# A change to a kernel

A Trainium2 kernel in raw Bass. Each change is traced through the code before it is run; then its result is given, and at the end why.

## The inputs

From the reference program:

~~~python
D_MODEL = 1024
BATCH = 1
SEQ = 128
DEPTH = 2
DEC_BATCH = 1
DEC_SEQ = 256
PAST_LEN = 128
GRID_W = 64
MIX_W = D_MODEL
NA_HEADS = 8
NA_HD = MIX_W // 2 // NA_HEADS
NA_W = NA_HEADS * NA_HD
NA_KH = 8
NA_KW = 16
NA_QCB = 16
NA_KCB = 32
CTX_QBLK = 128
GDN_HEADS = 4
GDN_DK = MIX_W // 2 // GDN_HEADS
GDN_DV = GDN_DK
GDN_W = GDN_HEADS * GDN_DV
CONV_K = 5
GDN_CHUNK = 64
ROPE_BASE = 10000.0
N_GROUPS = 4
EXP_PER_GROUP = 4
N_EXPERTS = N_GROUPS * EXP_PER_GROUP
TOP_K = 2
EXPERT_FF = D_MODEL // 2
EPS = 1e-6
N_IN = 3 * NA_W + 4 * GDN_W + 4 * GDN_HEADS
SPLITS = (NA_W, 2 * NA_W, 3 * NA_W, 3 * NA_W + 3 * GDN_W, 3 * NA_W + 4 * GDN_W, 3 * NA_W + 4 * GDN_W + 2 * GDN_HEADS)
kernel_name = "hybrid_na_gdn_hmoe_diffusion_step"
F32 = jnp.float32
~~~

The reference program's inputs, by name, type and shape:

~~~text
x_prompt: float32 [1, 128, 1024]
x_sample: float32 [1, 256, 1024]
c: float32 [1, 1024]
cache_k: float32 [1, 2, 128, 8, 64]
cache_v: float32 [1, 2, 128, 8, 64]
state_ssm: float32 [1, 2, 2, 4, 128, 128]
c_ctx: float32 [1024]
ada_w: float32 [2, 1024, 6144]
ada_b: float32 [2, 6144]
norm1_g: float32 [2, 1024]
norm2_g: float32 [2, 1024]
w_in: float32 [2, 1024, 3600]
w_out: float32 [2, 1024, 1024]
na_qn_g: float32 [2, 64]
na_kn_g: float32 [2, 64]
na_rpb: float32 [2, 8, 15, 31]
gdn_conv_w: float32 [2, 5, 1536]
gdn_a_log: float32 [2, 2, 4]
gdn_dt_bias: float32 [2, 2, 4]
gdn_norm_g: float32 [2, 128]
moe_w_rg: float32 [2, 1024, 4]
moe_b_rg: float32 [2, 4]
moe_w_re: float32 [2, 1024, 16]
moe_b_re: float32 [2, 16]
moe_w1: float32 [2, 16, 1024, 512]
moe_w3: float32 [2, 16, 1024, 512]
moe_w2: float32 [2, 16, 512, 1024]
~~~

## The kernel

This version passes the check below. Parts that the changes do not touch are left out, as marked.

~~~python
from contextlib import ExitStack
import concourse.bass as bass
import numpy as np
from concourse import mybir
ALU = mybir.AluOpType
ACT = mybir.ActivationFunctionType
F32 = mybir.dt.float32
BF16 = mybir.dt.bfloat16
I32 = mybir.dt.int32
U32 = mybir.dt.uint32
AX = mybir.AxisListType.X
P = 128
D = 1024
KC = D // P
CTX, LAT, PAST = 128, 256, 128
TOK = CTX + LAT
TILES = TOK // P
STREAM = [0, 1, 1]
DEPTH = 2
HEADS, HD = 8, 64
GRID_W, ROWS, NA_KW = 64, LAT // 64, 16
RPB_H, RPB_W = 15, 31
GH, GD = 4, 128
CONV = 5
N_IN = 3600
BA = 4 * GH
EXPERTS, GROUPS, PER = 16, 4, 4
FF = 512
EPS = 1e-6
BIG = 1.0e30
SLAB = 4096
N_ADA, N_WIN, N_OUT, N_MOE = 12, 7, 2, 3 * EXPERTS
EARLY = 4
PRE_SLOTS = 5
MOE_SLOTS = [1, 2, 3, 5, 4, 0]
STEP_WEIGHTS = [3.0, 2.0, 1.0] + 12 * [0.8] + [1.0, 1.0]
WEIGHTS = 24 * [0.8] + 3 * STEP_WEIGHTS
POINTS = len(WEIGHTS)
NORM_AT = [2, 9, 16]
CHUNKS = [(0, 0), (1, 2), (2, 1)]
OUTS = [[0], [], [2, 1]]
N_SMALL = 3 * DEPTH + 7
N_SCRAP = 920
LEVELS = 7
# ... lines 45 to 89 left out
def pre_slabs():
    out = []
    for l in range(DEPTH):
        ada = [("ada", l, i) for i in range(EARLY, N_ADA)]
        if l + 1 < DEPTH:
            ada += [("ada", l + 1, i) for i in range(EARLY)]
        first = [("ada", 0, i) for i in range(EARLY)] if l == 0 else []
        out.append(first + [("win", l, j) for j in range(N_WIN)] + ada + [("wout", l, j) for j in range(N_OUT)])
    return out
def mixing_plan(slabs):
# ... lines 100 to 103 left out
    for point in range(POINTS):
        due += share * WEIGHTS[point]
        now = []
        while todo and made < due - 1e-6:
            now.append(todo.pop(0))
            made += 1
# ... lines 110 to 119 left out
    def __init__(self):
        self.seen = {}
    def __call__(self, sem, more=1):
        self.seen[sem.name] = self.seen.get(sem.name, 0) + more
        return self.seen[sem.name]
def over(ap, n):
    return ap.unsqueeze(2).broadcast_to([ap.shape[0], ap.shape[1], n])
def heads(ap, n):
    return ap.unsqueeze(1).broadcast_to([ap.shape[0], n, ap.shape[1]])
def flat(a):
    return a.rearrange("p h n -> p (h n)")
def program(nc, x_prompt, x_sample, c, cache_k, cache_v, state_ssm, c_ctx, ada_w, ada_b, norm1_g,
# ... lines 132 to 134 left out
    OVER = (TOK + CAP - 1) // CAP - 1
    ctx = ExitStack()
    with ctx:
        def sb(name, shape, dt=F32):
            return ctx.enter_context(nc.sbuf_tensor(name, shape, dt))
        def sem(name):
            return ctx.enter_context(nc.semaphore(name))
        bank = [ctx.enter_context(nc.psum_tensor(f"bank{i}", [P, 512], F32)) for i in range(8)]
        tok_dram = nc.dram_tensor("tok_dram", [TOK, D], F32, kind="Internal").ap()
        expert_dram = nc.dram_tensor("expert_dram", [(1 + OVER) * EXPERTS * CAP, D], F32, kind="Internal").ap()
# ... lines 145 to 149 left out
        silu_c = sb("silu_c", [P, 16])
        mods = sb("mod", [P, DEPTH, 48, 2])
        mrow = sb("mrow", [2, 2, 512])
        w_ba = sb("w_ba", [P, DEPTH, KC, BA])
        w_rt = sb("w_rt", [P, DEPTH, KC, GROUPS + EXPERTS])
        b_rt = sb("b_rt", [P, DEPTH, GROUPS + EXPERTS])
        head_g = sb("head_g", [P, DEPTH, 2, HD])
        gdn_g = sb("gdn_g", [P, DEPTH, GD])
        gate_c = sb("gate_c", [P, DEPTH, 2, 8])
        small = sb("small", [P, N_SCRAP])
        idx = sb("idx", [P, EXPERTS], U32)
        idx_now = sb("idx_now", [P, 2], U32)
        idx_row = sb("idx_row", [P, TILES, 2], U32)
        most = sb("most", [1, 1], I32)
        tokid_b = sb("tokid_b", [P, TILES, 2], BF16)
        arena = sb("arena", [P, 19456])
        def tab(name):
            at, shape = where[name]
            size = int(np.prod(shape))
            flat = const[:, at:at + size]
            if len(shape) == 1:
                return flat
            names = "abcd"[:len(shape)]
            return flat.rearrange(f"p ({' '.join(names)}) -> p {' '.join(names)}",
                                  **{k: int(v) for k, v in zip(names, shape)})
        at_now = [0]
        def take(n, reset=None):
            if reset is not None:
                at_now[0] = reset
            at_now[0] += n
            assert at_now[0] <= 19456, at_now[0]
            return arena[:, at_now[0] - n:at_now[0]]
        ident, ones = tab("ident"), tab("ones")
        rows = take(3 * P, 0).rearrange("p (r n) -> p r n", r=3)
        gq = take(3 * 1536, 0).rearrange("p (t s h d) -> p t s h d", t=TILES, s=3, h=GH)
        zg = take(3 * 512).rearrange("p (t n) -> p t n", t=TILES)
        z = take(3 * 512, 6144).rearrange("p (t n) -> p t n", t=TILES)
        v_sb = take(3 * 512).rearrange("p (t n) -> p t n", t=TILES)
        v_past = take(512)
        k_past = take(512)
        qT = take(4 * TOK).rearrange("p (h n) -> p h n", h=4)
        kT = take(4 * 512).rearrange("p (h n) -> p h n", h=4)
        bias = take(2 * 1024).rearrange("p (b h n) -> p b h n", b=2, h=4)
        z_k = take(3 * 512, at_now[0] - 2048).rearrange("p (t n) -> p t n", t=TILES)
        at_now[0] += 512
        scratch = at_now[0]
        sq = take(1024).rearrange("p (b n) -> p b n", b=2)
        take(768)
        p_sb = take(768).rearrange("p (b n) -> p b n", b=2)
        pT = take(768).rearrange("p (b n) -> p b n", b=2)
        o_na = z[:, 0, :]
        SQ0 = scratch
        sq8 = take(1024, scratch).rearrange("p (h n) -> p h n", h=8)
        turn = take(1536, scratch).rearrange("p (b h a n) -> p b h a n", b=3, h=8, a=2)
        diag1 = take(TILES * P, scratch).rearrange("p (t n) -> p t n", t=TILES)
        junk1 = take(512)
        CW = 2 + CTX + 2 + 2 + LAT + 2
        CO = CW - 4
        conv_in = take(2 * CW, scratch + 1024).rearrange("p (b n) -> p b n", b=2)
        conv_acc = take(2 * CO).rearrange("p (b n) -> p b n", b=2)
        take(0, 6144)
        gb = [[take(512).rearrange("p (h n) -> p h n", h=GH) for _ in range(11)] for _ in range(2)]
        state = [take(512).rearrange("p (h n) -> p h n", h=GH) for _ in range(2)]
        o_acc = take(1024).rearrange("p (t n) -> p t n", t=2)
        gate1 = [arena[:, 6144 + 11 * 512 * d + 512:6144 + 11 * 512 * d + 3 * 512] for d in range(2)]
        slot5 = take(SLAB, 0)
        x_e = take(2048).rearrange("p (b n) -> p b n", b=2)
        xT_e = take(2048).rearrange("p (b k n) -> p b k n", b=2, k=KC)
        silu_a = take(1024).rearrange("p (b n) -> p b n", b=2)
        h_e = take(1024).rearrange("p (b n) -> p b n", b=2)
        hT_e = take(1024).rearrange("p (b k n) -> p b k n", b=2, k=4)
        y_e = take(2048).rearrange("p (b n) -> p b n", b=2)
        diag2 = take(TILES * P, at_now[0] - 2048).rearrange("p (t n) -> p t n", t=TILES)
        junk2 = take(512)
        take(2048 - TILES * P - 512)
        sel = take(768).bitcast(BF16).rearrange("p (t e n) -> p t e n", t=TILES, e=4)
        sel = [sel, y_e[:, 1, 0:768].bitcast(BF16).rearrange("p (t e n) -> p t e n", t=TILES, e=4)]
        gate2 = take(2048).rearrange("p (s n) -> p s n", s=2)
        tok_sb = take(3072).rearrange("p (t n) -> p t n", t=TILES)
        y_first = hT[:].rearrange("p k n -> p (k n)").rearrange("p (t n) -> p t n", t=TILES)
        y_second = take(3072, SLAB).rearrange("p (t n) -> p t n", t=TILES)
        at_small = [0]
        def sm(n):
            at_small[0] += n
            assert at_small[0] <= N_SCRAP
            return small[:, at_small[0] - n:at_small[0]]
        def smt(n):
            return sm(TILES * n).rearrange("p (t n) -> p t n", t=TILES)
        ss = sm(2 * TILES).rearrange("p (t n) -> p t n", t=TILES)
        ssum, rstd = sm(TILES), sm(TILES)
        nv, ny, nt = sm(24), sm(24), sm(24)
        hss = sm(16).rearrange("p (b n) -> p b n", b=2)
        hr = sm(16).rearrange("p (b n) -> p b n", b=2)
        ba, beta, decay, ga, gabs, ea = smt(16), smt(8), smt(8), smt(8), smt(8), sm(8)
        qss, qr = smt(8), smt(8)
        neg_max, row_sum = smt(8), smt(8)
        gsum, gexp = [sm(12) for _ in range(2)], [sm(12) for _ in range(2)]
        oss, orr = sm(12).rearrange("p (t n) -> p t n", t=TILES), sm(12).rearrange("p (t n) -> p t n", t=TILES)
        lg, r_exp = smt(20), smt(5)
        m_g, m_1, m_2, t3 = (sm(TILES) for _ in range(4))
        oh_g, oh1, oh2, el = (smt(4) for _ in range(4))
# ... lines 251 to 253 left out
        chosen, place, shifted = smt(16), smt(16), smt(16)
        pair_f, t1 = sm(8), sm(1)
        consts_in, rows_in, weights_in, x_in = map(sem, ("consts_in", "rows_in", "weights_in", "x_in"))
        dve_step, act_step, pool_step = map(sem, ("dve_step", "act_step", "pool_step"))
        for_dve, dve_emptied = sem("for_dve"), sem("dve_emptied")
        ada_full, ada_taken = sem("ada_full"), sem("ada_taken")
        sq_ready, combine_a, combine_b, combine_c = map(sem, ("sq_ready", "combine_a", "combine_b", "combine_c"))
# ... lines 261 to 263 left out
        silu_c_ready = sem("silu_c_ready")
        ss_ready = sem("ss_ready")
        scale_ready = sem("scale_ready")
        x_half = sem("x_half")
# ... lines 268 to 306 left out
        def expert_sems(tag):
            names = ("step", "gathering", "sel", "list_full", "list_taken", "idx_copied", "transposed", "xT", "a_full", "b_full",
                     "silu", "h", "hTp", "hT", "y_full", "y")
            s = {k: sem(f"{tag}_{k}") for k in names}
            s["gathered"] = [sem(f"{tag}_gathered{b}") for b in range(2)]
            s["y_stored"] = [sem(f"{tag}_y_stored{b}") for b in range(2)]
            return s
        es = expert_sems("moe")
        spare = [expert_sems(f"over{l}") for l in range(DEPTH)]
        spare_in = [[sem(f"over{l}_in{i}") for i in range(6)] for l in range(DEPTH)]
        def slot(s):
            return ring[:, s, :] if s < PRE_SLOTS else slot5
        def wide(s):
            return slot(s).rearrange("p (k n) -> p k n", k=KC)
        PRE = pre_slabs()
# ... lines 322 to 327 left out
        def arrived(eng, *name):
            eng.wait_ge(slab_in[pre_slot[name]], 16 * pre_turn[name])
        def store_debug(eng, name, ap):
            if debug and name in debug:
                eng.dma_start(debug[name], ap).then_inc(out_stored, 16)
        slab_job = {}
# ... lines 334 to 336 left out
        def _(pe):
            n = Counts()
            jobs = {"dve": 0, "act": 0, "ada": 0}
            def dve_bank(*name):
                b = jobs["dve"]
                jobs["dve"] += 1
                job[name] = b + 1
                if b >= 3:
                    pe.wait_ge(dve_emptied, b - 2)
                return bank[b % 3]
            def act_bank(*name):
                b = jobs["act"]
                jobs["act"] += 1
                job[name] = b + 1
                if b >= 3:
                    pe.wait_ge(act_emptied, b - 2)
                return bank[4 + b % 3]
            def mm(out, lhsT, rhs, start=True, stop=True):
                return nc.tensor.matmul(out, lhsT, rhs, start=start, stop=stop)
            def tr(out, src, rows_=P):
                return nc.tensor.transpose(out, src, ident[0:rows_, 0:rows_])
            def tr4(b, src):
                for q in range(4):
                    last = tr(b[:, q * P:(q + 1) * P], src[:, q * P:(q + 1) * P])
                return last
# ... lines 362 to 368 left out
            def ada_product(slab, k):
                if k == 0:
                    arrived(pe, *slab)
                    if jobs["ada"]:
                        pe.wait_ge(ada_taken, jobs["ada"])
                last = mm(bank[3][0:2, :], silu_c[:, k:16:8], wide(pre_slot[slab])[:, k, :], k == 0, k == KC - 1)
                if k == KC - 1:
                    last.then_inc(ada_full, 1)
                    jobs["ada"] += 1
                    slab_job[slab] = ("ada", jobs["ada"])
            def ada_cols(slab):
                no = slab_job[slab][1]
                pe.wait_ge(ada_taken, no)
                b = dve_bank("mod_col", *slab)
                for q in range(4):
                    last = tr(b[:, 2 * q:2 * q + 2], mrow[:, (no - 1) % 2, q * P:(q + 1) * P], 2)
                last.then_inc(for_dve, 1)
# ... lines 386 to 390 left out
            ada_cols(("ada", 0, EARLY - 1))
            for l in range(DEPTH):
                plan = mixing_plan([name for name in PRE[l][EARLY if l == 0 else 0:] if name[0] == "ada"])
                def point(p):
                    products, _, cols_ = plan[p]
                    for slab in cols_:
                        ada_cols(slab)
                    for slab, k in products:
                        ada_product(slab, k)
                def gate_rows(which):
                    for s in range(2):
                        for half in range(2):
                            c0 = (2, 5)[which - 1] * KC + 4 * half
                            b = act_bank("gate", l, which, s, half)
                            for q in range(4):
                                last = mm(b[:, q * P:(q + 1) * P], mods[:, l, c0 + q, s:s + 1].broadcast_to([P, P]), ident)
                            last.then_inc(for_act, 1)
                def transposed_norm(which, t0=0, t1=TILES):
                    for t in range(t0, t1):
                        pe.wait_ge(scale_ready, n(scale_ready))
                        for half in range(2):
                            if half:
                                b = act_bank("norm", l, which, t, half)
                            else:
                                b = dve_bank("norm", l, which, t, half)
                            for q in range(4):
                                c0 = (4 * half + q) * P
                                last = mm(b[:, q * P:(q + 1) * P], x[:, t, c0:c0 + P], (diag1, diag2)[which - 1][:, t, :])
                            last.then_inc(for_act if half else for_dve, 1)
                def tile_in(which, t):
                    pe.wait_ge(dve_emptied, job["norm", l, which, t, 0])
                    pe.wait_ge(act_emptied, job["norm", l, which, t, 1])
                transposed_norm(1)
                def token_major(i, t):
                    w = wide(pre_slot["win", l, i])
                    b = act_bank("win", l, i, t)
                    for k in range(KC):
                        last = mm(b[:], hT[:, k, t * P:(t + 1) * P], w[:, k, :], k == 0, k == KC - 1)
                    last.then_inc(for_act, 1)
                    slab_job["win", l, i] = ("act", jobs["act"])
# ... lines 431 to 443 left out
                def conv_cols(f):
                    pe.wait_ge(silu_ready, n(silu_ready))
                    b = act_bank("conv_back", l, f)
                    off = (0, CTX + 4, CTX + 4 + P)
                    for t in range(TILES):
                        last = tr(b[:, t * P:(t + 1) * P], conv_acc[:, f % 2, off[t]:off[t] + P])
                    last.then_inc(for_act, 1)
# ... lines 451 to 475 left out
                def score(u):
                    t, h = units[u]
                    half = slice(64 * (h % 2), 64 * (h % 2) + 64)
                    keys = slice(0, P) if t == 0 else slice(P, 512)
                    b = act_bank("score", l, u)
                    last = mm(b[:, 0:keys.stop - keys.start], qT[half, h // 2, t * P:(t + 1) * P],
                              kT[half, h // 2, keys], True, t == 0)
                    if t:
                        pe.wait_ge(bias_ready, 4 * l + 2 * (t - 1) + h // 4 + 1)
                        last = mm(b[:, 0:LAT], tab("flip"), bias[:, h // 4, h % 4, :], False, True)
                    last.then_inc(for_act, 1)
                def probs_cols(u):
                    t, h = units[u]
                    pe.wait_ge(act_emptied, job["score", l, u])
                    b = act_bank("probs", l, u)
                    for q in range(1 if t == 0 else 3):
                        last = tr(b[:, q * P:(q + 1) * P], p_sb[:, u % 2, q * P:(q + 1) * P])
                    last.then_inc(for_act, 1)
                def weigh(u):
                    t, h = units[u]
                    pe.wait_ge(act_emptied, job["probs", l, u])
                    if h == 0 and (t or l):
                        pe.wait_ge(o_na_ready, 3 * l + t)
                    values = [v_sb[:, 0, :]] if t == 0 else [v_sb[:, 1, :], v_sb[:, 2, :], v_past]
                    for q, v in enumerate(values):
                        last = mm(bank[7][:, h * HD:(h + 1) * HD], pT[:, u % 2, q * P:(q + 1) * P],
                                  v[:, h * HD:(h + 1) * HD], q == 0, q == len(values) - 1)
                    last.then_inc(pv_done, 1)
                def mixed_cols(ready, src, *name):
                    pe.wait_ge(ready, n(ready))
                    tr4(act_bank(*name), src).then_inc(for_act, 1)
# ... lines 507 to 509 left out
                for u in range(len(units)):
                    probs_cols(u)
                    if u > 2 and u % 8 == 2:
                        mixed_cols(o_na_ready, o_na, "o_na", l, u // 8 - 1)
                    if u:
# ... lines 515 to 637 left out
                def logits(t):
                    tile_in(2, t)
                    for k in range(KC):
                        last = mm(bank[3][:, t * 20:(t + 1) * 20], hT[:, k, t * P:(t + 1) * P], w_rt[:, l, k, :],
                                  k == 0, k == KC - 1)
                    last.then_inc(logits_full, 1)
# ... lines 644 to 662 left out
                def lists(s, first):
                    for group in range(4):
                        g = first // 4 + group
                        pe.wait_ge(s["sel"], g + 1)
                        if g >= 2:
                            pe.wait_ge(s["list_taken"], g - 1)
                        for e in range(4):
                            for t in range(TILES):
                                last = mm(bank[6 + group % 2][:, 2 * e:2 * e + 2], sel[group % 2][:, t, e, :], tokid_b[:, t, :],
                                          t == 0, t == TILES - 1)
                        last.then_inc(s["list_full"], 1)
                def run_experts(s, slab_sems, first):
                    def tokens(j, pair):
                        pe.wait_ge(s["gathered"][j], 16 * (pair + 1))
                        for half in range(2):
                            tr4(bank[half], x_e[:, j, half * 512:(half + 1) * 512]).then_inc(s["transposed"], 1)
                    def step(e, j, pair, kind=""):
# ... lines 680 to 695 left out
                        if kind != "first":
                            down(e - 1, 1 - j, pair + (j - 1), kind == "second" and first == 0)
                    def h_cols(e, j):
                        pe.wait_ge(s["h"], e + 1)
                        tr4(bank[0], h_e[:, j, :]).then_inc(s["hTp"], 1)
                    def down(e, j, pair, first_ever=False):
                        w2 = slot(MOE_SLOTS[3 * j + 2]).rearrange("p (k n) -> p k n", k=4)
                        pe.wait_ge(slab_sems[3 * j + 2], 16 * (pair + 1))
                        for half in range(2):
                            if not first_ever:
                                pe.wait_ge(s["y"], e * 2 + half - 1)
                            for k in range(4):
                                last = mm(bank[6 + half][:], hT_e[:, j, k, :], w2[:, k, half * 512:(half + 1) * 512],
                                          k == 0, k == 3)
                            last.then_inc(s["y_full"], 1)
# ... lines 711 to 734 left out
        def _(sp):
# ... lines 736 to 743 left out
            def expert_slabs(i, l):
                for j in range(2):
                    e = l * EXPERTS + 2 * i + j
                    yield moe_w1.rearrange("l e (k p) n -> p (l e) k n", p=P)[:, bass.ds(e, 1)]
                    yield moe_w3.rearrange("l e (k p) n -> p (l e) k n", p=P)[:, bass.ds(e, 1)]
                    yield moe_w2.rearrange("l e (k p) n -> p (l e) k n", p=P)[:, bass.ds(e, 1)]
            def put(s, src, done):
                dst = slot(s).rearrange("p (o k n) -> p o k n", o=1, k=src.shape[2])
                sp.dma_start(dst, src).then_inc(done, 16)
            def slab_done(name):
                who, no = slab_job[name]
                sp.wait_ge({"dve": for_dve, "act": for_act, "ada": ada_full}[who], no)
            def moe_done(s, m, e):
                e = e + m // 3
                if m % 3 == 2:
                    sp.wait_ge(s["y_full"], e * 2 + 2)
                else:
                    sp.wait_ge(s["a_full"] if m % 3 == 0 else s["b_full"], e + 1)
            def store_y(s, e, rel, j, offset):
                sp.wait_ge(s["y"], e * 2 + 2)
                dst = expert_dram.rearrange("(e r) n -> r e n", r=CAP)[:, bass.ds(rel + offset * EXPERTS, 1)]
                sp.dma_start(dst, y_e[0:CAP, j, :].unsqueeze(1)).then_inc(s["y_stored"][j], 16)
            for l in range(DEPTH):
                for i, name in enumerate(PRE[l]):
                    if l and i == 0:
                        sp.wait_ge(y_in[TILES - 1], 32 * l)
                    s = pre_slot[name]
# ... lines 771 to 816 left out
            for t in range(TILES):
                sp.wait_ge(x_ready, TILES * (2 * DEPTH - 1) + t + 1)
                dst = y_prompt[0] if t == 0 else y_sample[0, (t - 1) * P:t * P]
                sp.dma_start(dst, x[:, t, :]).then_inc(out_stored, 16)
            sp.wait_ge(out_stored, 16 * (TILES + len(debug or ())))
            sp.wait_ge(kv_stored, 32 * DEPTH)
            sp.wait_ge(state_out, 32 * DEPTH)
            for b in range(2):
                sp.wait_ge(es["y_stored"][b], 16 * DEPTH * EXPERTS // 2)
        @block.scalar
        def _(act):
            n = Counts()
            def filled(*name):
                act.wait_ge(for_act, job[name])
                return bank[4 + (job[name] - 1) % 3]
            def link(ins):
                ins.then_inc(act_step, 1)
                act.wait_ge(act_step, n(act_step))
            def f(out, in_, func=ACT.Copy, **kw):
                return nc.scalar.activation(out, in_, func, **kw)
            act.dma_start(x[:, 0, :], x_prompt[0]).then_inc(x_in, 16)
            act.dma_start(x[:, 1:3, :], x_sample.rearrange("b (t p) n -> p (b t) n", p=P)).then_inc(x_in, 16)
            for l in range(DEPTH):
                act.dma_start(w_ba[:, l], w_in[l].rearrange("(k p) n -> p k n", p=P)[:, :, N_IN - BA:N_IN]).then_inc(weights_in, 16)
                act.dma_start(w_rt[:, l, :, 0:4], moe_w_rg[l].rearrange("(k p) n -> p k n", p=P)).then_inc(weights_in, 16)
# ... lines 842 to 852 left out
            def squares(l, which, t, half):
                if n.seen.get(ss_ready.name):
                    act.wait_ge(ss_ready, n.seen[ss_ready.name])
                n(ss_ready)
                f((junk1, junk2)[which - 1], x[:, t, half * 512:(half + 1) * 512], ACT.Square,
                  accum_out=ss[:, t, half:half + 1]).then_inc(ss_ready, 1)
            def modulated(l, which, t):
                shift, scale = ((0, 1), (3, 4))[which - 1]
                b = filled("norm", l, which, t, 1)
                for q in range(4):
                    k, s = 4 + q, STREAM[t]
                    last = f(hT[:, k, t * P:(t + 1) * P], b[:, q * P:(q + 1) * P], ACT.Identity,
                             scale=mods[:, l, scale * KC + k, s:s + 1], bias=mods[:, l, shift * KC + k, s:s + 1])
                last.then_inc(act_emptied, 1)
            def gate_rows(l, which):
                for s in range(2):
                    dst = gate1[s] if which == 1 else gate2[:, s, :]
                    for half in range(2):
                        b = filled("gate", l, which, s, half)
                        f(dst[:, half * 512:(half + 1) * 512], b[:]).then_inc(act_emptied, 1)
            for l in range(DEPTH):
                for t in range(TILES):
                    if l:
# ... lines 876 to 882 left out
                def token_tile(which, t):
                    b = filled("win", l, which, t)
                    j = 3 * which + t
                    if which == 2:
                        f(v_sb[:, t, :], b[:]).then_inc(act_emptied, 1)
                        return
                    f((z, z_k)[which][:, t, :], b[:])
                    if j >= 2:
                        act.wait_ge(zn_ready, 6 * l + j - 1)
                    f(sq[:, j % 2, :], b[:], ACT.Square).then_inc(act_emptied, 1)
                def qk_cols(which, t):
                    b = filled("qkT", l, which, t)
                    dst = (qT, kT)[which]
                    f(dst[:, :, t * P:(t + 1) * P], b[:].rearrange("p (h n) -> p h n", h=4)).then_inc(act_emptied, 1)
                def bias_lot(lot):
                    t, h4 = 1 + lot // 2, lot % 2
                    for row in range(2):
                        q_row = 2 * (t - 1) + row
                        for h in range(4):
                            at = ((l * HEADS + 4 * h4 + h) * RPB_H + 7 - q_row) * RPB_W + NA_KW - GRID_W
                            src = bass.AP(na_rpb.tensor, at, [[1, GRID_W], [RPB_W, ROWS], [1, GRID_W]])
                            dst = bias[row * GRID_W:(row + 1) * GRID_W, h4, h, :].rearrange("p (r n) -> p r n", r=ROWS)
                            act.dma_start(dst, src).then_inc(bias_in[h4], 16)
# ... lines 906 to 917 left out
                def conv_silu(c):
                    act.wait_ge(conv_ready, 12 * l + c + 1)
                    f(conv_acc[:, c % 2, :], conv_acc[:, c % 2, :], ACT.Silu).then_inc(silu_ready, 1)
                def conv_back(c):
                    b = filled("conv_back", l, c)
                    f(gq[:, :, c // 4, c % 4, :], b[:, 0:TOK].rearrange("p (t n) -> p t n", t=TILES)).then_inc(act_emptied, 1)
# ... lines 924 to 939 left out
                def probs(u):
                    t, h = divmod(u, HEADS)
                    keys = CTX if t == 0 else LAT + PAST
                    b = filled("score", l, u)
                    act.wait_ge(s_ready, 24 * l + u + 1)
                    f(p_sb[:, u % 2, 0:keys], b[:, 0:keys], ACT.Exp, bias=neg_max[:, t, h:h + 1],
                      accum_out=row_sum[:, t, h:h + 1]).then_inc(act_emptied, 1)
                def probs_T(u):
                    keys = CTX if u < HEADS else LAT + PAST
                    b = filled("probs", l, u)
                    if l or u >= 2:
                        act.wait_ge(pv_done, 24 * l + u - 1)
                    f(pT[:, u % 2, 0:keys], b[:, 0:keys]).then_inc(act_emptied, 1)
                def mixed_T(name, t, k0):
                    b = filled(name, l, t)
                    f(hT[:, k0:k0 + 4, t * P:(t + 1) * P], b[:].rearrange("p (k n) -> p k n", k=4)).then_inc(act_emptied, 1)
                probs(0)
                for u in range(TILES * HEADS):
# ... lines 958 to 966 left out
                    if u in (10, 14):
                        bias_lot(2 + (u - 10) // 4)
                    if u > 2 and u % 8 == 2:
                        mixed_T("o_na", u // 8 - 1, 0)
                mixed_T("o_na", 2, 0)
                for step in range(3):
# ... lines 973 to 999 left out
                    for t in OUTS[step]:
                        act.wait_ge(dve_emptied, job["o", l, step, t % 2 if step else 1])
                        if step and t == 1:
                            act.wait_ge(osq_ready, 3 * l + 2)
                        for h in range(GH):
# ... lines 1005 to 1031 left out
                    def tokens_T(e, j, first_ever=False):
                        for half in range(2):
                            act.wait_ge(s["transposed"], e * 2 + half + 1)
                            if not first_ever:
                                act.wait_ge(s["b_full"], e - 1)
                            f(xT_e[:, j, 4 * half:4 * half + 4, :],
                              bank[half][:].rearrange("p (k n) -> p k n", k=4)).then_inc(s["xT"], 1)
                    def silu(e, j, first_ever=False):
                        act.wait_ge(s["a_full"], e + 1)
                        if not first_ever:
                            act.wait_ge(s["h"], e - 1)
                        f(silu_a[:, j, :], bank[2 + j][:], ACT.Silu).then_inc(s["silu"], 1)
                    def h_T(e, j):
                        act.wait_ge(s["hTp"], e + 1)
                        f(hT_e[:, j, :, :], bank[0][:].rearrange("p (k n) -> p k n", k=4)).then_inc(s["hT"], 1)
                    def step(e, j, first_ever=False):
                        h_T(e - 1, 1 - j)
                        silu(e, j, first_ever)
                        tokens_T(e + 1, 1 - j)
# ... lines 1051 to 1071 left out
        def _(dve):
            n = Counts()
            vec = nc.vector
            last_job = [0]
            def filled(*name):
                assert job[name] == last_job[0] + 1, name
                last_job[0] += 1
                dve.wait_ge(for_dve, job[name])
                return bank[(job[name] - 1) % 3]
            def link(ins):
                ins.then_inc(dve_step, 1)
                dve.wait_ge(dve_step, n(dve_step))
            def tt(out, a, b, op=ALU.mult):
                return vec.tensor_tensor(out, a, b, op)
            def ts(out, a, s1, s2=None, op0=ALU.mult, op1=None):
                if op1 is None:
                    return vec.tensor_scalar(out, a, s1, None, op0)
                return vec.tensor_scalar(out, a, s1, s2, op0, op1)
            def stt(out, a, s, b, op0, op1):
                return vec.scalar_tensor_tensor(out, a, s, b, op0, op1)
            b = filled("cols")
            vec.tensor_copy(cols[:, 0, :], b[:, 0:P])
            vec.tensor_copy(cols[:, 1, 0:120], b[:, P:P + 120])
            vec.tensor_copy(cols[:, 2, 0:16], b[:, 256:272]).then_inc(dve_emptied, 1)
            dve.wait_ge(consts_in, 16)
            vec.tensor_copy(tokid_b[:], tab("tokid"))
            dve.wait_ge(c_exp, 1)
            link(ts(silu_c[:], silu_c[:], 1.0, op0=ALU.add))
            link(vec.reciprocal(silu_c[:], silu_c[:]))
            tt(silu_c[:], silu_c[:], cols[:, 2, 0:16]).then_inc(silu_c_ready, 1)
            def inverse_root(dst, src, scale, done=None):
                m = dst.shape[1]
                v, y, t = nv[:, 0:m], ny[:, 0:m], nt[:, 0:m]
                link(ts(v, src, scale, EPS, ALU.mult, ALU.add))
                link(ts(y.bitcast(I32), v.bitcast(I32), 1, op0=ALU.logical_shift_right))
                link(ts(y.bitcast(I32), y.bitcast(I32), -1.0, float(0x5f3759df), ALU.mult, ALU.add))
                for step in range(3):
                    link(tt(t, y, y))
                    link(stt(t, t, -0.5, v, ALU.mult, ALU.mult))
                    ins = stt(dst if step == 2 else y, t, 1.5, y, ALU.add, ALU.mult)
                    if step == 2 and done:
                        ins.then_inc(done, 1)
                        dve.wait_ge(done, n(done))
                    else:
                        link(ins)
            def token_scales(l, which, t0, t1):
                dve.wait_ge(ss_ready, 12 * l + 6 if which == 1 else 12 * l + 9 + t1)
                link(tt(ssum[:, t0:t1], ss[:, t0:t1, 0], ss[:, t0:t1, 1], ALU.add))
                inverse_root(rstd[:, t0:t1], ssum[:, t0:t1], 1.0 / D)
                for t in range(t0, t1):
                    ts((diag1, diag2)[which - 1][:, t, :], ident, rstd[:, t:t + 1]).then_inc(scale_ready, 1)
            def ada_row(slab):
                no = slab_job[slab][1]
                dve.wait_ge(ada_full, no)
                vec.tensor_copy(mrow[:, (no - 1) % 2, :], bank[3][0:2, :]).then_inc(ada_taken, 1)
            def ada_col(slab):
                _, layer, i = slab
                b = filled("mod_col", *slab)
                tt(mods[:, layer, 4 * i:4 * i + 4, :], b[:, 0:8].rearrange("p (q s) -> p q s", s=2),
                   over(cols[:, 0, 48 * layer + 4 * i:48 * layer + 4 * i + 4], 2), ALU.add).then_inc(dve_emptied, 1)
                if i in (3, 9):
                    dve.wait_ge(dve_emptied, job[("mod_col", *slab)])
                    m, g0 = (1, 96) if i == 3 else (4, 112)
                    part = mods[:, layer, m * KC:(m + 1) * KC, :]
                    link(stt(part, part, 1.0, over(cols[:, 0, g0 + KC * layer:g0 + KC * layer + KC], 2),
                             ALU.add, ALU.mult))
            for i in range(EARLY):
                ada_row(("ada", 0, i))
                if i:
                    ada_col(("ada", 0, i - 1))
            ada_col(("ada", 0, EARLY - 1))
            dve.wait_ge(weights_in, 16 * N_SMALL)
            for l in range(DEPTH):
                mod = mods[:, l]
                plan = mixing_plan([name for name in PRE[l][EARLY if l == 0 else 0:] if name[0] == "ada"])
                def point(p):
                    _, rows_, cols_ = plan[p]
                    for slab in cols_:
                        ada_col(slab)
                    for slab in rows_:
                        ada_row(slab)
                def modulated(which):
                    shift, scale = ((0, 1), (3, 4))[which - 1]
                    for t in range(TILES):
                        s = STREAM[t]
                        b = filled("norm", l, which, t, 0)
                        for k in range(4):
                            last = ts(hT[:, k, t * P:(t + 1) * P], b[:, k * P:(k + 1) * P],
                                      mod[:, scale * KC + k, s:s + 1], mod[:, shift * KC + k, s:s + 1],
                                      ALU.mult, ALU.add)
                        last.then_inc(dve_emptied, 1)
                token_scales(l, 1, 0, TILES)
                modulated(1)
                for j in range(6):
                    which, t = divmod(j, 3)
                    dst = (z, z_k)[which][:, t, :]
                    dst3 = dst.rearrange("p (h n) -> p h n", h=HEADS)
                    dve.wait_ge(act_emptied, job["win", l, which, t])
                    link(vec.reduce_sum(hss[:, j % 2, :], sq[:, j % 2, :].rearrange("p (h n) -> p h n", h=HEADS), AX))
                    inverse_root(hr[:, j % 2, :], hss[:, j % 2, :], 1.0 / HD)
                    link(tt(dst3, dst3, over(hr[:, j % 2, :], HD)))
                    stt(dst3, dst3, (HD ** -0.5, 1.0)[which], heads(head_g[:, l, which, :], HEADS),
                        ALU.mult, ALU.mult).then_inc(zn_ready, 1)
                for c in range(12):
                    acc, src = conv_acc[:, c % 2, :], conv_in[:, c % 2, :]
                    dve.wait_ge(act_emptied, job["conv", l, c])
                    if c >= 2:
                        dve.wait_ge(for_act, job["conv_back", l, c - 2])
                    for tap in range(CONV):
                        w = cols[:, 1, 60 * l + 12 * tap + c:60 * l + 12 * tap + c + 1]
                        if tap == 0:
                            link(ts(acc, src[:, 0:CO], w))
                        elif tap < CONV - 1:
                            link(stt(acc, src[:, tap:tap + CO], w, acc, ALU.mult, ALU.add))
                        else:
                            stt(acc, src[:, tap:tap + CO], w, acc, ALU.mult, ALU.add).then_inc(conv_ready, 1)
                b = filled("ba", l)
                vec.tensor_copy(ba, b[:, 0:48].rearrange("p (t n) -> p t n", t=TILES)).then_inc(dve_emptied, 1)
                dve.wait_ge(dve_emptied, job["ba", l])
                link(tt(ga, ba[:, :, 8:16], heads(gate_c[:, l, 1, :], TILES), ALU.add))
                stt(gabs, ga, -1.0, ga, ALU.mult, ALU.max).then_inc(gates_x, 1)
                def maxima(u):
                    t, h = divmod(u, HEADS)
                    keys = CTX if t == 0 else LAT + PAST
                    dve.wait_ge(for_act, job["score", l, u])
                    b = bank[4 + (job["score", l, u] - 1) % 3]
                    vec.tensor_reduce(neg_max[:, t, h:h + 1], b[:, 0:keys], AX, ALU.max, negate=True).then_inc(s_ready, 1)
                def outputs(t):
                    dve.wait_ge(pv_done, 24 * l + 8 * (t + 1))
                    if t:
                        dve.wait_ge(for_act, job["o_na", l, t - 1])
                    link(vec.reciprocal(row_sum[:, t, :], row_sum[:, t, :]))
                    tt(o_na.rearrange("p (h n) -> p h n", h=HEADS), bank[7][:].rearrange("p (h n) -> p h n", h=HEADS),
                       over(row_sum[:, t, :], HD)).then_inc(o_na_ready, 1)
                for u in range(TILES * HEADS):
                    maxima(u)
                    if u >= 2:
                        point(u - 2)
                    if u > 8 and u % 8 == 1:
                        outputs(u // 8 - 1)
                    if u == 6:
# ... lines 1213 to 1227 left out
                def gated(t, dst):
                    acc = o_acc[:, max(t - 1, 0), :]
                    acc3 = acc.rearrange("p (h n) -> p h n", h=GH)
                    link(tt(acc3, acc3, over(orr[:, t, :], GD)))
                    tt(dst, acc, zg[:, t, :]).then_inc(og_ready, 1)
                def gated_output(t, dst):
                    dve.wait_ge(osq_ready, 3 * l + t + 1)
                    dve.wait_ge(zg_scaled, 3 * l + 3)
                    inverse_root(orr[:, t, :], oss[:, t, :], 1.0 / GD)
                    gated(t, dst)
# ... lines 1238 to 1307 left out
                for j in range(N_OUT):
                    for t in range(TILES):
# ... lines 1310 to 1318 left out
                        if j:
                            token_scales(l, 2, t, t + 1)
                modulated(2)
                dve.wait_ge(logits_full, 3 * l + 3)
                link(tt(lg, bank[3][:, 0:60].rearrange("p (t n) -> p t n", t=TILES), heads(b_rt[:, l, :], TILES), ALU.add))
                def best(one_hot, top, values):
                    link(vec.reduce_max(top, values, AX))
                    link(tt(one_hot, values, over(top, 4), ALU.is_equal))
                    link(tt(one_hot, one_hot, heads(tab("first"), TILES)))
                    link(vec.reduce_max(t3, one_hot, AX))
                    link(tt(one_hot, one_hot, over(t3, 4), ALU.is_equal))
# ... lines 1330 to 1345 left out
                b = filled("place", l)
                vec.reduce_max(t1, b[:, 48:64], AX)
                stt(place, b[:, 0:48].rearrange("p (t n) -> p t n", t=TILES), 1.0, chosen, ALU.add,
                    ALU.mult).then_inc(dve_emptied, 1)
                dve.wait_ge(dve_emptied, job["place", l])
                vec.tensor_copy(most[:], t1[0:1, :]).then_inc(counted, 1)
                def lists(s, first, offset):
                    def link(ins):
                        ins.then_inc(s["step"], 1)
                        dve.wait_ge(s["step"], n(s["step"]))
                    link(ts(shifted, place, -float(offset + 1), op0=ALU.add))
                    def take_list(group):
                        dve.wait_ge(s["list_full"], first // 4 + group + 1)
                        link(vec.tensor_copy(pair_f, bank[6 + group % 2][:, 0:8]))
                        pf = pair_f.rearrange("p (e c) -> p e c", c=2)
                        stt(idx[:, 4 * group:4 * group + 4], pf[:, :, 1], float(P), pf[:, :, 0],
                            ALU.mult, ALU.add).then_inc(s["list_taken"], 1)
                        dve.wait_ge(s["list_taken"], first // 4 + group + 1)
# ... lines 1364 to 1387 left out
                def run_experts(s, first):
                    def product(e, j, first_ever=False):
                        dve.wait_ge(s["silu"], e + 1)
                        dve.wait_ge(s["b_full"], e + 1)
                        if not first_ever:
                            dve.wait_ge(s["hTp"], e - 1)
                        tt(h_e[:, j, :], silu_a[:, j, :], bank[4 + j][:]).then_inc(s["h"], 1)
                    def result(e, j, pair, first_ever=False):
                        for half in range(2):
                            dve.wait_ge(s["y_full"], e * 2 + half + 1)
                            if not first_ever:
                                dve.wait_ge(s["y_stored"][j], 16 * pair)
                            vec.tensor_copy(y_e[:, j, half * 512:(half + 1) * 512], bank[6 + half][:]).then_inc(s["y"], 1)
                    pair = first // 2
                    product(first, 0, first == 0)
                    product(first + 1, 1, first == 0)
                    result(first, 0, pair, first == 0)
                    def two_experts(i, first_ever=False):
                        e = i * 2 + first
                        product(e, 0)
                        result(e - 1, 1, i + (pair - 1), first_ever)
                        product(e + 1, 1)
                        result(e, 0, i + pair)
                    two_experts(1, first == 0)
                    with dve.Fori(2, EXPERTS // 2) as i:
                        two_experts(i)
                    result(first + EXPERTS - 1, 1, pair + EXPERTS // 2 - 1)
                run_experts(es, l * EXPERTS)
                top = dve.value_load(most[0:1, 0:1])
                with dve.If(top > CAP):
                    for again in range(OVER):
                        if again:
                            dve.wait_ge(spare[l]["y_stored"][1], 16 * again * EXPERTS // 2)
                        else:
                            dve.wait_ge(es["y_stored"][1], 16 * (l + 1) * EXPERTS // 2)
                        lists(spare[l], again * EXPERTS, (again + 1) * CAP)
                        run_experts(spare[l], again * EXPERTS)
                for t in range(TILES + 1):
                    if t < TILES:
                        dve.wait_ge(combine_a, 3 * l + t + 1)
                        a = y_first[:, t, :]
                        stt(a, y_second[:, t, :], w_tok[:, t, 1:2], a, ALU.mult, ALU.add).then_inc(combine_b, 1)
                    if t:
                        dve.wait_ge(combine_c, 3 * l + t)
                        tt(x[:, t - 1, :], x[:, t - 1, :], y_first[:, t - 1, :], ALU.add).then_inc(x_ready, 1)
        @block.gpsimd
        def _(pool):
            n = Counts()
            gp = nc.gpsimd
            def link(ins):
                ins.then_inc(pool_step, 1)
                pool.wait_ge(pool_step, n(pool_step))
            def tt(out, a, b, op=ALU.mult):
                return gp.tensor_tensor(out, a, b, op)
            pool.wait_ge(consts_in, 16)
            for l in range(DEPTH):
                if l:
                    pool.wait_ge(x_ready, 6 * l)
                pool.dma_start(k_past, cache_k[0, l].rearrange("s h d -> s (h d)")).then_inc(past_in, 16)
                pool.dma_start(v_past, cache_v[0, l].rearrange("s h d -> s (h d)")).then_inc(past_in, 16)
                gp.memset(conv_in, 0.0).then_inc(pads_ready, 1)
                pool.wait_ge(zn_ready, 6 * l + 4)
                pool.dma_start(new_k[0, l].rearrange("s h d -> s (h d)"), z_k[:, 0, :]).then_inc(kv_stored, 16)
                pool.wait_ge(act_emptied, job["win", l, 2, 0])
                pool.dma_start(new_v[0, l].rearrange("s h d -> s (h d)"), v_sb[:, 0, :]).then_inc(kv_stored, 16)
                pool.wait_ge(kv_stored, 32 * (l + 1))
                def mask_bias(lot):
                    h4 = lot % 2
                    pool.wait_ge(bias_in[h4], 128 * (2 * l + lot // 2 + 1))
                    tt(bias[:, h4], bias[:, h4], heads(tab("window").rearrange("p r n -> p (r n)"), 4),
                       ALU.add).then_inc(bias_ready, 1)
                def squared(t):
                    qk = gq[:, t, 0:2].rearrange("p s h d -> p (s h) d")
                    tt(sq8, qk, qk).then_inc(sq_ready, 1)
                def lengths_and_turn(t):
                    qk = gq[:, t, 0:2].rearrange("p s h d -> p (s h) d")
                    pool.wait_ge(qr_ready, 3 * l + t + 1)
                    ins = tt(qk, qk, over(qr[:, t, :], GD))
                    if t:
                        link(ins)
                        v = qk.rearrange("p h (a b n) -> p h a b n", a=2, b=2)
                        x1, x2 = v[:, :, :, 0, :], v[:, :, :, 1, :]
                        cos_, sin_ = (tab(k)[:, t - 1].unsqueeze(1).broadcast_to([P, 8, 2, 32]) for k in ("cos", "sin"))
                        tt(turn[:, 0], x1, cos_)
                        tt(turn[:, 1], x2, sin_)
                        link(tt(turn[:, 2], x1, sin_))
                        link(tt(x1, turn[:, 0], turn[:, 1], ALU.subtract))
                        link(tt(turn[:, 0], x2, cos_))
                        ins = tt(x2, turn[:, 2], turn[:, 0], ALU.add)
                    ins.then_inc(gq_normed, 1)
                    pool.wait_ge(gq_normed, 3 * l + t + 1)
# ... lines 1479 to 1528 left out
                    def gather(e, rel, j, first_ever=False):
                        if not first_ever:
                            pool.wait_ge(s["transposed"], e * 2 - 2)
                        gp.tensor_copy(idx_now[:, j:j + 1], idx[:, bass.ds(rel, 1)]).then_inc(s["idx_copied"], 1)
                        pool.wait_ge(s["idx_copied"], e + 1)
                        pool.sem_inc(s["gathering"])
                        pool.indirect_dma_start(
                            out=x_e[:, j, :], out_offset=None, in_=tok_dram,
                            in_offset=bass.IndirectOffsetOnAxis(ap=idx_now[:, j:j + 1], axis=0)).then_inc(s["gathered"][j], 16)
# ... lines 1538 to 1546 left out
                def gather_rows(rows_):
                    for t in range(TILES):
                        for c_, dst in enumerate((y_first, y_second)):
                            pool.indirect_dma_start(
                                out=dst[:, t, :], out_offset=None, in_=expert_dram[0:rows_, :],
                                in_offset=bass.IndirectOffsetOnAxis(ap=idx_row[:, t, c_:c_ + 1], axis=0)
                            ).then_inc(y_in[t], 16)
# ... lines 1554 to 1566 left out
_INS = ["x_prompt", "x_sample", "c", "cache_k", "cache_v", "state_ssm", "c_ctx", "ada_w", "ada_b", "norm1_g",
        "norm2_g", "w_in", "w_out", "na_qn_g", "na_kn_g", "na_rpb", "gdn_conv_w", "gdn_a_log", "gdn_dt_bias",
        "gdn_norm_g", "moe_w_rg", "moe_b_rg", "moe_w_re", "moe_b_re", "moe_w1", "moe_w3", "moe_w2"]
_OUTS = [(1, CTX, D), (1, LAT, D), (1, DEPTH, CTX, HEADS, HD), (1, DEPTH, CTX, HEADS, HD),
         (1, DEPTH, 2, GH, GD, GD)]
def kernel(**inputs):
    import concourse.bacc as _bacc
# ... lines 1574 to 1577 left out
    for name in _INS:
        a = np.ascontiguousarray(inputs[name])
        arrays[f"in_{name}_dram"] = a
        args.append(nc.dram_tensor(f"in_{name}_dram", a.shape, mybir.dt.from_np(a.dtype), kind="ExternalInput").ap())
    arrays["in_tables_dram"] = tables
    args.append(nc.dram_tensor("in_tables_dram", tables.shape, F32, kind="ExternalInput").ap())
    for i, shape in enumerate(_OUTS):
        args.append(nc.dram_tensor(f"out_{i}_dram", shape, F32, kind="ExternalOutput").ap())
# ... lines 1586 to 1589 left out
~~~

## The check

Each version is built for the chip and then run in the instruction-level simulator with its race detector on. The run must end, and the outputs must be finite and agree with the reference within bounds. A version can fail by a data race, a semaphore race, a deadlock, NaN or inf, wrong values, a read of memory that it has not written, or a refusal by the build. The simulator fills memory that was never written with NaN and refuses most reads of bytes that still belong to an earlier tile.

## Change 1, to the kernel above

~~~diff
--- before.py
+++ after.py
@@ -1115,7 +1115,7 @@
                     else:
                         link(ins)
             def token_scales(l, which, t0, t1):
-                dve.wait_ge(ss_ready, 12 * l + 6 if which == 1 else 12 * l + 9 + t1)
+                dve.wait_ge(ss_ready, 12 * l + 2 * t1 if which == 1 else 12 * l + 9 + t1)
                 link(tt(ssum[:, t0:t1], ss[:, t0:t1, 0], ss[:, t0:t1, 1], ALU.add))
                 inverse_root(rstd[:, t0:t1], ssum[:, t0:t1], 1.0 / D)
                 for t in range(t0, t1):
@@ -1160,7 +1160,10 @@
                                       mod[:, scale * KC + k, s:s + 1], mod[:, shift * KC + k, s:s + 1],
                                       ALU.mult, ALU.add)
                         last.then_inc(dve_emptied, 1)
-                token_scales(l, 1, 0, TILES)
+                if l == 0:
+                    token_scales(l, 1, 0, TILES)
+                else:
+                    token_scales(l, 1, 1, TILES)
                 modulated(1)
                 for j in range(6):
                     which, t = divmod(j, 3)
@@ -1430,6 +1433,8 @@
                     if t:
                         dve.wait_ge(combine_c, 3 * l + t)
                         tt(x[:, t - 1, :], x[:, t - 1, :], y_first[:, t - 1, :], ALU.add).then_inc(x_ready, 1)
+                    if t == 1 and l + 1 < DEPTH:
+                        token_scales(l + 1, 1, 0, 1)
         @block.gpsimd
         def _(pool):
             n = Counts()
~~~

### Trace

1. Hunks.
 - Hunk 1, `token_scales`: the `which == 1` threshold on `ss_ready` becomes `12 * l + 2 * t1`.
 - Hunk 2: layer 0 still scales tiles 0..2; layer 1 scales tiles 1..2 at its start. Touches `ss`, `ssum`, `rstd`, `nv/ny/nt`, `diag1`, `scale_ready`.
 - Hunk 3: in the combine loop of layer 0 at `t == 1`, `token_scales(1, 1, 0, 1)` runs after the add into `x[:, 0, :]`. It writes `ssum[:, 0:1]`, `rstd[:, 0:1]` and `diag1[:, 0, :]`.

2. Thresholds. Layer 0, t1=3: 0+6=6, as before. Early call: 12+2=14. Layer 1, t1=3: 12+6=18, as before. `squares` waits on its own previous count before each increment, so ACT is the single ordered producer: 12 after layer 0, then 13 and 14 for tile 0 if ACT goes tile by tile, as the loop `for t in range(TILES)` indicates. Its body (lines 876-882) is left out. A wait for 14 is met by those two increments only.

3. Does the early wait deadlock? ACT needs tile 0's final `x`, which is `x_ready` = 4. DVE issues that increment just before the new call. ACT must first leave its layer 0 tail, left out (1051-1071). The printed DVE side waits `combine_a` for tile 1 before this point. Tile 2's `combine_a` may still be outstanding; whether its producer needs a DVE step first is not printed. Nothing printed closes a cycle, and no cycle is claimed.

4. Counts on `scale_ready`. PE waits 1, 2, 3 in layer 0, then on through layer 0's norm 2 to 6, then 7, 8, 9 for layer 1. The early call gives 7 for tile 0; the later call gives 8 and 9. Tile order is kept.

5. Small buffers. `inverse_root` with m=1 uses `nv[:, 0:1]` and so on; every instruction goes through `link`, the last included, so the later call with m=2 starts after completion. `rstd[:, 0:1]` is complete before the `ts` into `diag1`. The scalar operand is not stale.

6. Does `diag1` own its bytes during the combine? Arena columns from the `take` calls:
 - From 6144: `z` to 7680, `v_sb` to 9216, `v_past` to 9728, `k_past` to 10240, `qT` to 11776, `kT` to 13824, `bias` to 15872. `z_k` restarts at 13824 and ends at 15360; plus 512 gives `scratch` = 15872.
 - `diag1 = take(TILES * P, scratch)`: 15872..16256. Tile 0 is 15872..16000. `junk1` is 16256..16768.
 - Expert phase: `slot5` 0..4096, `x_e` to 6144, `xT_e` to 8192, `silu_a` to 9216, `h_e` to 10240, `hT_e` to 11264, `y_e` to 13312. `diag2` restarts at 11264, to 11648; `junk2` to 12160; the filler 2048-384-512 = 1152 to 13312. `sel` to 14080. `gate2 = take(2048)`: 14080..16128. `tok_sb` 16128..19200.
 So `gate2[:, 0, :]` is 14080..15104 and `gate2[:, 1, :]` is 15104..16128. Tile 0 of `diag1` falls on `gate2[:, 1, 768:896]`. ACT's `junk1` misses `gate2`.

7. Is `gate2[:, 1, :]` still live? `STREAM = [0, 1, 1]`, so tiles 1 and 2 take row 1. Expert rows carry no stream, so the gate is applied after the gather. DVE's printed combine is `y_first += w * y_second`, giving `combine_b`, then a wait on `combine_c`, then `x += y_first` with no gate. The gate product therefore lies between `combine_b` and `combine_c`, a two-tensor product that ACTIVATE's per-partition scale cannot form along the free dimension; it must be Pool's, in the left-out lines 1554-1566.

8. Order at DVE's t=1: `combine_b` for tile 1 is raised, `combine_c` for tile 0 is awaited, `x` tile 0 is added, then the new call waits only for `ss_ready` 14 and its own links, then writes 15872..16000. `combine_c` for tile 1 is awaited only at t=2. Pool's read of row 1 for tile 1 and the DVE write have no edge between them: the ACT squares of tile 0 hang on `x_ready` 4, not on tile 1's product. The architecture page of the Trainium skill says engines run in parallel and are ordered only by semaphores.

9. Tile 2: its `combine_b` follows the `diag1` write on DVE, so Pool then multiplies 128 columns of tile 2 by a diagonal matrix, mostly zeros, instead of the gate. That is ordered and wrong on every schedule. In the former code the write followed the last `combine_c` wait (t=3), which kept `gate2` safe.

10. Weighing: tile 1's unordered read and write is met first, in the same combine phase, before any output is compared; the missing edge exists on every schedule. The wrong gate for tile 2 would show only in final values. The unseen ACT tail leaves a small chance of a hang. The forecast is a data race on `gate2[:, 1, 768:896]` between DVE's `diag1` write and Pool's gate product.

Verdict before the run: it fails with a data race (chance of passing: 4 in 100).

### Result

The version failed with a data race.

~~~text
RaceCondition: Single-core race (core 0)
WRITE(arena) without proper synchronization with prior op READ(arena) which is Pool instruction #142, but this WRITE is only synchronized with Pool instructions through #141.
Prior Instruction I-12657 :  PL TensorTensor wait:S[combine_b]>=2 out=[dt.float32@hT_set+1024:[[3072, 128], [1, 1024]]] in=[dt.float32@hT_set+1024:[[3072, 128], [1, 1024]], dt.float32@arena_set+15104:[[19456, 128], [1, 1024]]] op=AluOpType.mult  update:S[combine_c]++1
Current Instruction I-10719 : DVE TensorScalarPtr wait:S[dve_step]>=322 out=[dt.float32@arena_set+15872:[[19456, 128], [1, 128]]] in=[dt.float32@const_set:[[3355, 128], [1, 128]], dt.float32@small_set+9:[[920, 128], [1, 1]]] op0=AluOpType.mult reverse0=False op1=AluOpType.bypass reverse1=False apply_transpose=False is_tensor_scalar_addr=False is_scalar_tensor_tensor=False is_tensor_tensor_scan=False negate_second_output=False  update:S[scale_ready]++1
~~~

## Trying a fix

Steps 6 to 8 found this fault: DVE's I-10719 writes `diag1[:, 0, :]` at 15872 while Pool #142 (I-12657) reads gate row 15104..16128; DVE knows Pool only through #141. Moving `diag1` off `gate2` also spares tile 2, and keeps the early scale.

~~~diff
--- before.py
+++ after.py
@@ -202,6 +202,6 @@
         sq8 = take(1024, scratch).rearrange("p (h n) -> p h n", h=8)
         turn = take(1536, scratch).rearrange("p (b h a n) -> p b h a n", b=3, h=8, a=2)
-        diag1 = take(TILES * P, scratch).rearrange("p (t n) -> p t n", t=TILES)
-        junk1 = take(512)
+        diag1 = take(TILES * P, 19456 - TILES * P).rearrange("p (t n) -> p t n", t=TILES)
+        junk1 = take(512, scratch + TILES * P)
         CW = 2 + CTX + 2 + 2 + LAT + 2
         CO = CW - 4
~~~

`diag1` now fills 19072..19456 and `junk1` stays at 16256..16768, so neither meets `gate2`. The new range shares bytes with `pT`, `o_acc` and the last 128 columns of `tok_sb`. The first two are written well after PE reads `diag1`; `tok_sb` is likely dead once the experts gather. PE may now start tile 0's norm during the combine, but its banks were released before ACT's squares and DVE's combine. Left-out lines carry the remaining risk. Chance of passing: 82 in 100.

The patched version passed the check.

The run confirms that the build and the race detector accept `diag1` at 19072..19456 with the early call kept. The patch cures the fault by separating the bytes; it adds no wait and gives up no part of the change. That `tok_sb` is dead by then, and that the banks are released before the squares, are guesses at left-out lines, which the run only bears out. The patched version was not run on a chip.

## Why change 1 failed

The rule is in the message, and the architecture page of the Trainium skill agrees: engines run in parallel and only semaphores order them, so a write must follow a wait that covers each earlier read of its bytes by another engine. Before the change, the `diag1` write came after the last `combine_c` wait, at t=3, and that protected the gate row. A chip could be harmed: tile 1 may read the diagonal early, and tile 2 always would (not run).

The trace in hindsight. The forecast was right, and steps 6 to 8 decided it. Step 7 inferred from left-out lines that Pool does the gate product; the message settles that. Step 2's tile-by-tile order of ACT's squares, and step 8's claim that they hang on `x_ready` 4, rest on left-out lines. Step 3's doubt about a hang is eased: the patched version keeps the early call and ran to its end. The second fault, which step 9 describes, is absent from the patched version, because `diag1` no longer touches `gate2`.

To carry over. When a call is moved earlier across a phase boundary in a kernel with a hand-laid arena, compute the column range of each buffer it writes and check that every read or write of those columns by another engine that must come before the moved write is covered by a wait already passed at the new place.
